# A change to a kernel

A Trainium2 kernel in raw Bass for eight cores. Each change is traced through the code before it is run; then its result is given, and at the end why.

## The inputs

From the reference program:

~~~python
D_MODEL = 1024
BATCH = 1
SEQ = 256
DEPTH = 1
MIX_WIDTH = D_MODEL
FOURIER_WIDTH = D_MODEL // 4
FOURIER_GROUPS = 4
FOURIER_GROUP_DIM = FOURIER_WIDTH // FOURIER_GROUPS
ATTN_WIDTH = MIX_WIDTH - FOURIER_WIDTH
HEAD_DIM = 64
ATTN_HEADS = ATTN_WIDTH // HEAD_DIM
IN_PROJ_WIDTH = FOURIER_WIDTH + 3 * ATTN_WIDTH
DILATED_BRANCHES = ((128, 1), (512, 4), (2048, 16))
Q_BLOCK = 128
ROPE_THETA = 10000.0
NEG_INF = -1e30
PEER_N_KEYS = 128
PEER_N_EXPERTS = PEER_N_KEYS * PEER_N_KEYS
PEER_HEADS = 8
PEER_KEY_DIM = 128
PEER_HALF = PEER_KEY_DIM // 2
PEER_TOPK = 16
TOKEN_CHUNK = 128
LN_EPS = 1e-5
DEEPNORM_ALPHA = (2.0 * DEPTH) ** 0.25
DEEPNORM_BETA = (8.0 * DEPTH) ** -0.25
kernel_name = "hymba_fnet_longnet_peer_encoder"
_drawn_inputs = setup_inputs
def setup_inputs(seed: int = 0) -> dict:
    key = jax.random.key(seed)
    ks = jax.random.split(key, 18)
    d = D_MODEL
    x = _normal(ks[0], (BATCH, SEQ, d), 1.0)
    c = _normal(ks[1], (BATCH, d), 1.0)
    positions = (jnp.arange(SEQ, dtype=jnp.int32)[None, :]
                 + jax.random.randint(ks[2], (BATCH, 1), 0, 1024, dtype=jnp.int32))
    w_ada = _normal(ks[3], (DEPTH, d, 6 * d), 0.2 * d ** -0.5)
    b_ada = _normal(ks[4], (DEPTH, 6 * d), 0.01)
    w_in = _normal(ks[5], (DEPTH, d, IN_PROJ_WIDTH), d ** -0.5)
    b_in = _normal(ks[6], (DEPTH, IN_PROJ_WIDTH), 0.01)
    w_fourier = _normal(ks[7], (DEPTH, FOURIER_GROUPS, FOURIER_GROUP_DIM, FOURIER_GROUP_DIM), FOURIER_GROUP_DIM ** -0.5)
    w_out = _normal(ks[8], (DEPTH, MIX_WIDTH, d), DEEPNORM_BETA * MIX_WIDTH ** -0.5)
    b_out = _normal(ks[9], (DEPTH, d), 0.01)
    ln1_gain = 1.0 + _normal(ks[10], (DEPTH, d), 0.02)
    ln1_bias = _normal(ks[11], (DEPTH, d), 0.02)
    w_peer_q = _normal(ks[12], (DEPTH, d, PEER_HEADS * PEER_KEY_DIM), d ** -0.5)
    peer_subkeys = _normal(ks[13], (DEPTH, PEER_HEADS, 2, PEER_N_KEYS, PEER_HALF), PEER_HALF ** -0.5)
    peer_u = _normal(ks[14], (DEPTH, PEER_N_EXPERTS, d), d ** -0.5)
    peer_v = _normal(ks[15], (DEPTH, PEER_N_EXPERTS, d), DEEPNORM_BETA)
    ln2_gain = 1.0 + _normal(ks[16], (DEPTH, d), 0.02)
    ln2_bias = _normal(ks[17], (DEPTH, d), 0.02)
    return {"x": x, "c": c, "positions": positions,
            "w_ada": w_ada, "b_ada": b_ada, "w_in": w_in, "b_in": b_in,
            "w_fourier": w_fourier, "w_out": w_out, "b_out": b_out,
            "ln1_gain": ln1_gain, "ln1_bias": ln1_bias,
            "w_peer_q": w_peer_q, "peer_subkeys": peer_subkeys,
            "peer_u": peer_u, "peer_v": peer_v,
            "ln2_gain": ln2_gain, "ln2_bias": ln2_bias}
def setup_inputs(seed=0):
    import zlib
    import numpy as np
    out = dict(_drawn_inputs(seed))
    spreads = {}
    factors = {'b_in': 3.024, 'ln2_gain': 2.86, 'ln2_bias': 2.874}
    for name, (base, spread) in spreads.items():
        noise = np.random.default_rng([zlib.crc32(name.encode()), seed]).standard_normal(out[name].shape)
        drawn = base * np.exp(spread * noise) if base else spread * noise
        out[name] = __import__('jax').numpy.asarray(drawn.astype(out[name].dtype))
    for name, factor in factors.items():
        out[name] = (out[name] * factor).astype(out[name].dtype)
    return out
~~~

## The kernel

This version passes the check below. Parts that the changes do not touch are left out, as marked.

~~~python
import math
import numpy as np
import concourse.bass as bass
from concourse import mybir
from contextlib import ExitStack
NCORES = 8
D, S = 1024, 256
KD = D // 128
OWN = S // NCORES
NJ = 128 // OWN
QC = D // NJ
FW, AW, NH, HD = 256, 768, 12, 64
NI = NH // NJ
NEXP, NK, PH, TOPK = 16384, 128, 8, 16
ALPHA = 2.0 ** 0.25
EPS = 1e-5
HEAD = [[2 * j, (8, 10, 9, 11)[j], 2 * j + 1] for j in range(NJ)]
WK, WV, WQ, WF, WEND = 0, AW, 2 * AW, 3 * AW, 3 * AW + FW
PITCH = 4096 + 256
WIN_PITCH, X_PITCH = 2 * WEND + 256, 2 * D + 256
T_MASK, T_SEQ, T_SUM, T_FREQ, T_IOTA, T_END = 0, 64, 192, 256, 288, 304
R_GAIN1, R_BIAS1, R_GAIN2, R_BIAS2, R_END = (n * QC for n in range(5))
R_GATE1, R_BOUT, R_GATE2, R_SPREAD = (n * QC for n in range(4))
R_OPEN_END = R_SPREAD + 128
M_C, M_SCALE1, M_SHIFT1, M_SCALE2, M_SHIFT2, M_VALUE, M_END = 0, 8, 16, 24, 32, 40, 46
K_TABLE, K_WF, K_CHAN, K_SMALL, K_POS, K_END = 0, 304, 432, 560, 608, 616
SLOTS = 9
GATHERS = 2 * TOPK
IDS_AT = (0, 1, 8, 16, 17, 24)
LATE = 2
SPLIT, HALF = 3, QC // 2
KEEP = {**{n: (512, 512) for n in range(GATHERS - 8, GATHERS - 3)}, GATHERS - 3: (512,)}
KEEP_LAST = 256
LOW_DVE = 512
def peer_encoder(nc, x, pack, rows, open_rows, in_bias, ada1, win, wmid, skt,
                 peer_uv, out):
    f32, f32r, i32, u32 = mybir.dt.float32, mybir.dt.float32r, mybir.dt.int32, mybir.dt.uint32
    ALU, ACT, AX = mybir.AluOpType, mybir.ActivationFunctionType, mybir.AxisListType
    with ExitStack() as ctx:
        base = (nc.sbuf_base + 63) // 64 * 64
        top = [0]
        def at(name, word, n, dt=f32):
            return nc.alloc_sbuf_tensor_at(name, [128, n], dt, offset=base + 4 * word)
        def new(name, n, dt=f32):
            top[0] += (n + 7) // 8 * 8
            return at(name, top[0] - (n + 7) // 8 * 8, n, dt)
        def sem(name):
            return ctx.enter_context(nc.semaphore(name))
        SLOT = [9216 * (n // 2) + 4096 * (n % 2) for n in range(8)]
        top[0] = 36864
        piece = [at(f"slot{n}", SLOT[n], 4096 + 1024 * (n % 2)) for n in range(8)]
        experts = at("experts", SLOT[4], SLOTS * 2 * D)
        STAGE = SLOT[7]
        rows4 = at("rows4", STAGE, R_END + NI * HD)
        bias_row = at("bias_row", STAGE + 1216, AW + FW)
        win_hi = [at(f"win_hi{q}", SLOT[2 * q], 2 * 2 * AW, f32r) for q in range(4)]
        win_lo = [at(f"win_lo{q}", SLOT[2 * q + 1], 2 * WEND, f32r) for q in range(4)]
        R1, R2, R3 = top[0], top[0] + 2048, top[0] + 4096
        top[0] += 6144
        hn = at("hn", R1, 2048)
        keys = at("keys", R1, 2 * AW)
        skT = at("skT", R1, PH * NK)
        hnT = at("hnT", R2, KD * S)
        keyT = at("keyT", R2, 6 * S)
        hT_hi = at("hT_hi", R3, KD * S, f32r)
        hT_lo = at("hT_lo", R2, KD * S, f32r)
        vals = at("vals", R3, 2 * AW)
        h2x = at("h2x", R3, KD * 128)
        prob, probT = new("prob", NI * S), new("probT", NI * S)
        wsel = at("wsel", top[0] - 2 * NI * S, GATHERS * OWN)
        mod2 = at("mod2", top[0] - 2 * NI * S, 2 * QC)
        acc, rope_w = at("acc", top[0] - 2 * NI * S, 512), at("rope_w", top[0] - 2 * NI * S + 512, 192)
        rowq, row_open = new("rowq", R_END), new("row_open", R_OPEN_END)
        xqs, x1, gate1, gate2, tq, hq = (new(n, QC) for n in ("xqs", "x1", "gate1", "gate2", "tq", "hq"))
        ht = at("ht", top[0] - 5 * QC, 2 * 2 * S)
        qr = at("qr", top[0] - 5 * QC, 2 * NI * HD)
        gtn, gt = new("gtn", KD * 64), new("gt", KD * 64)
        cands = at("cands", top[0] - 512, 512)
        mixT, h2T, qpT = new("mixT", KD * OWN), new("h2T", KD * OWN), new("qpT", 2 * 128)
        wcs_mask = new("wcs_mask", 512)
        wcs, mask = wcs_mask[:, 0:256], wcs_mask[:, 256:512]
        ident_t, same_t, group_t = new("ident", 128), new("same", 128), new("group", NJ)
        qz = new("qz", NH * OWN)
        packed = new("packed", K_END)
        const, smalls = packed[:, K_TABLE:K_TABLE + T_END], packed[:, K_SMALL:K_SMALL + M_END]
        wf, chans = packed[:, K_WF:K_WF + 128], packed[:, K_CHAN:K_CHAN + 128]
        poss = packed[:, K_POS:K_POS + 3].bitcast(i32)
        ones = new("ones", 128)
        csil, csilr = new("csil", 8), new("csilr", KD * OWN)
        modc, modc2 = new("modc", 16), new("modc2", 16)
        posf = new("posf", 3)
        rope_t = new("rope_t", 96)
        rope_cs = new("rope_cs", 192)
        stat, stat4 = new("stat", 16), new("stat4", 12 * NJ)
        eps = new("eps", 2)
        smax, ssum = new("smax", 6), new("ssum", 6)
        zt = new("zt", 128)
        subx = at("subx", R2, 512)
        candx = at("candx", R2 + 512, 256)
        onehot = at("onehot", R2 + 768, 256)
        cand8 = at("cand8", R2 + 1024, 64)
        sv, tv = new("sv", 64), new("tv", 32)
        si, tpos = new("si", 64, u32), new("tpos", 32, u32)
        sif, places = new("sif", 64), new("places", 16, u32)
        key_id, ids, lead = new("key_id", 16), new("ids", 32, i32), new("lead", 2)
        late_ids = new("late_ids", 3 * LATE, i32)
        gate, gsum, dots, act_w = new("gate", 32), new("gsum", 4), new("dots", 32), new("act_w", 32)
        assert base + 4 * top[0] <= 229376, top[0]
        PS = ctx.enter_context(nc.psum_tensor("PS", [128, 4096], f32))
        SCORE, PROBT = (7, 2, 5), (4, 1, 3)
        FLIP = (2, 5, 6, 7)
        SUB = ((0, 6), (1, 7))
        def bank(n, a=0, b=512):
            return PS[:, 512 * n + a:512 * n + b]
        group4 = group_t[:, :]
        stat_own, stat_quads = (a.rearrange("p (j b) -> p j b", j=NJ) for a in (stat4[:, 0:6 * NJ], bank(5, 0, 6 * NJ)))
        halves_own = stat4[:, :].rearrange("p (j b) -> p j b", j=NJ)
        halves_quads = bank(5, 0, 12 * NJ)
        ident = ident_t[:, :]
        maskT = const[:, T_MASK:T_MASK + 64].rearrange("p (t n) -> p t n", t=2)
        seq = const[:, T_SEQ:T_SEQ + 128].rearrange("p (t n) -> p t n", t=2)
        seq_sum = const[:, T_SUM:T_SUM + 64]
        same_token = same_t[:, :]
        sel4 = row_open[0:4, R_SPREAD:R_OPEN_END]
        own = same_t[:, 0:OWN]
        freq = const[:, T_FREQ:T_FREQ + 32]
        iota16 = const[:, T_IOTA:T_IOTA + 16]
        hn3 = hn[:, :].rearrange("p (t d) -> p t d", t=2)
        hnT3 = hnT[:, :].rearrange("p (k t) -> p k t", k=KD)
        ht4 = ht[:, :].rearrange("p (b k t) -> p b k t", b=2, k=2)
        hT_hi3 = hT_hi[:, :].rearrange("p (k t) -> p k t", k=KD)
        hT_lo3 = hT_lo[:, :].rearrange("p (k t) -> p k t", k=KD)
        hi3 = [w[:, :].rearrange("p (k n) -> p k n", k=2) for w in win_hi]
        lo3 = [w[:, :].rearrange("p (k n) -> p k n", k=2) for w in win_lo]
        gtn3 = gtn[:, :].rearrange("p (k n) -> p k n", k=KD)
        gt3 = gt[:, :].rearrange("p (k n) -> p k n", k=KD)
        csilr3 = csilr[:, :].rearrange("p (k t) -> p k t", k=KD)
        keys3 = keys[:, :].rearrange("p (t n) -> p t n", t=2)
        keyT3 = keyT[:, :].rearrange("p (n t) -> p n t", n=6)
        vals3 = vals[:, :].rearrange("p (t n) -> p t n", t=2)
        prob3 = prob[:, :].rearrange("p (i k) -> p i k", i=NI)
        probT4 = probT[:, :].rearrange("p (i k q) -> p i k q", i=NI, k=2)
        mixT3 = mixT[:, :].rearrange("p (k t) -> p k t", k=KD)
        h2T4 = h2T[:, :].rearrange("p (b j t) -> p b j t", b=2, j=NJ)
        qz3 = qz[:, :].rearrange("p (i n) -> p i n", i=NI)
        wcs4 = wcs.rearrange("p (n c m) -> p n c m", n=2, c=2)
        skT3 = skT[:, :].rearrange("p (h k) -> p h k", h=PH)
        rope_cs4 = rope_cs[:, :].rearrange("p (a t f) -> p a t f", a=2, t=3)
        rope_w4 = rope_w[:, :].rearrange("p (a t f) -> p a t f", a=2, t=3)
        wsel3 = wsel[:, :].rearrange("p (n t) -> p n t", n=GATHERS)
        def row(n):
            return rowq[:, n:n + QC]
        def expert(n):
            return experts[:, 2 * D * (n % SLOTS):2 * D * (n % SLOTS + 1)]
        def expert_u(n):
            return expert(n)[:, 0:D]
        def expert_v(n):
            return expert(n)[:, D:2 * D]
        def expert_in(eng, n):
            eng.wait_ge(in_expert[n % SLOTS], 16 * (n // SLOTS + 1))
        ADA, WIN = [0, 2, 4, 6], [1, 3, 5, 7]
        OUT, GATE1, SCALE2, SHIFT2, GATE2, PEERQ = 8, 10, 12, 14, 16, 18
        ada3 = [piece[n][:, :].rearrange("p (k n) -> p k n", k=KD) for n in ADA]
        win3 = [piece[n][:, :].rearrange("p (k n) -> p k n", k=2) for n in WIN]
        def mid3(n):
            return piece[n % 8][:, 0:4096].rearrange("p (k n) -> p k n", k=4)
        pe_xq, xq_ok = sem("pe_xq"), sem("xq_ok")
        in_x, in_pack, in_rows, in_open = sem("in_x"), sem("in_pack"), sem("in_rows"), sem("in_open")
        ones_pool, ident_ok, same_ok = sem("ones_pool"), sem("ident_ok"), sem("same_ok")
        in_sk, in_bias_row = sem("in_sk"), sem("in_bias_row")
        in_piece = [sem(f"in_piece{n}") for n in range(20)]
        in_half = [sem(f"in_half{n}") for n in range(5)]
        in_expert = [sem(f"in_expert{n}") for n in range(SLOTS)]
        in_late_v = [[sem(f"in_late_v{n}_{h}") for n in range(LATE)] for h in range(2)]
        stored = sem("stored")
        ones_ok, qz_zero, csil_ok, csilr_ok = sem("ones_ok"), sem("qz_zero"), sem("csil_ok"), sem("csilr_ok")
        pe_rows, rows_ok, hn_ok, pe_hnT, hnT_ok = (
            sem("pe_rows"), sem("rows_ok"), sem("hn_ok"), sem("pe_hnT"), sem("hnT_ok"))
        pe_gt, gtn_ok, pe_wcs, wcs_ok = sem("pe_gt"), sem("gtn_ok"), sem("pe_wcs"), sem("wcs_ok")
        whi_ok, wlo_dve, wlo_pool, hth_ok, htl_ok = (
            sem("whi_ok"), sem("wlo_dve"), sem("wlo_pool"), sem("hth_ok"), sem("htl_ok"))
        var_ok, root_ok, ang_ok, sin_ok = sem("var_ok"), sem("root_ok"), sem("ang_ok"), sem("sin_ok")
        acc_ok, pe_mod, mod_ok, hT_dve, hT_act, gt_ok = (
            sem("acc_ok"), sem("pe_mod"), sem("mod_ok"), sem("hT_dve"), sem("hT_act"), sem("gt_ok"))
        pe_q, pe_k, pe_v, pe_win = sem("pe_q"), sem("pe_k"), sem("pe_v"), sem("pe_win")
        rope_q, rope_k, pe_qT, qz_ok, pe_kT, kT_dve, kT_act, v_ok, zt_ok = (
            sem("rope_q"), sem("rope_k"), sem("pe_qT"), sem("qz_ok"), sem("pe_kT"), sem("kT_dve"),
            sem("kT_act"), sem("v_ok"), sem("zt_ok"))
        pe_score, smax_ok, exp_ok, norm_ok, pe_pT, pT_ok = (
            sem("pe_score"), sem("smax_ok"), sem("exp_ok"), sem("norm_ok"), sem("pe_pT"), sem("pT_ok"))
        pe_av, pe_mixa, mixa_ok, mix_ok, pe_z = (
            sem("pe_av"), sem("pe_mixa"), sem("mixa_ok"), sem("mix_ok"), sem("pe_z"))
        pe_gate, pe_mod2, mod2_ok, pe_mod2T, modc2_ok = (
            sem("pe_gate"), sem("pe_mod2"), sem("mod2_ok"), sem("pe_mod2T"), sem("modc2_ok"))
        h2x_ok = sem("h2x_ok")
        ms_ok, pe_stats, hq_ok, pe_hqT, h2T_ok = (
            sem("ms_ok"), sem("pe_stats"), sem("hq_ok"), sem("pe_hqT"), sem("h2T_ok"))
        pe_q2, q2_ok, pe_qpT, qpT_ok, pe_sub, pe_hrep = (
            sem("pe_q2"), sem("q2_ok"), sem("pe_qpT"), sem("qpT_ok"), sem("pe_sub"), sem("pe_hrep"))
        ids_ok, late_ok, topv_ok, gexp_ok, dot_ok, gelu_ok, wsel_ok, pe_y = (
            sem("ids_ok"), sem("late_ok"), sem("topv_ok"), sem("gexp_ok"), sem("dot_ok"), sem("gelu_ok"), sem("wsel_ok"), sem("pe_y"))
        pe_late, final_ok = sem("pe_late"), sem("final_ok")
        dve_chain, topk_chain, pool_chain = sem("dve_chain"), sem("topk_chain"), sem("pool_chain")
        block = ctx.enter_context(nc.Block())
        @block.sync
        def _(sp):
            sp.dma_start(hn[0:32, :], x[0:32, 0:2 * D]).then_inc(in_x, 16)
            sp.dma_start(hn[32:128, :], x[32:128, 0:2 * D]).then_inc(in_x, 16)
            sp.dma_start(packed[:, :], pack).then_inc(in_pack, 16)
            for n in (*range(16), PEERQ, PEERQ + 1, GATE2, GATE2 + 1):
                slot = piece[n % 8]
                if n == 7:
                    sp.wait_ge(pe_wcs, 1)
                if n in (8, 10, 12, 14):
                    sp.wait_ge(pe_win, (n - 8) // 2 + 1)
                if n == PEERQ:
                    sp.wait_ge(pe_gate, 1)
                if n == GATE2:
                    sp.wait_ge(pe_z, 1)
                if n in ADA:
                    sp.dma_start(slot[:, :], ada1[n // 2, :, 0:4096]).then_inc(in_piece[n], 16)
                elif n in WIN:
                    sp.dma_start(slot[:, 0:WEND], win[n // 2, :, 0:WEND]).then_inc(in_half[n // 2], 16)
                    sp.dma_start(slot[:, WEND:], win[n // 2, :, WEND:2 * WEND]).then_inc(in_piece[n], 16)
                elif n == PEERQ + 1:
                    sp.dma_start(slot[:, 0:2048], wmid[n - 8, :, 0:2048]).then_inc(in_half[4], 16)
                    sp.dma_start(slot[:, 2048:4096], wmid[n - 8, :, 2048:4096]).then_inc(in_piece[n], 16)
                else:
                    sp.dma_start(slot[:, 0:4096], wmid[n - 8, :, 0:4096]).then_inc(in_piece[n], 16)
                if n == PEERQ + 1:
                    sp.wait_ge(pe_kT, 4)
                    sp.dma_start(skT[:, :], skt).then_inc(in_sk, 16)
            sp.wait_ge(final_ok, 1)
            sp.dma_start(out, hq[:, :]).then_inc(stored, 16)
            sp.wait_ge(stored, 16)
        @block.gpsimd
        def _(pool):
# ... lines 238 to 243 left out
            def link(ins):
                count[0] += 1
                ins.then_inc(pool_chain, 1)
                pool.wait_ge(pool_chain, count[0])
# ... lines 248 to 253 left out
            TURN = 2.0 * math.pi
# ... lines 255 to 257 left out
            ROUND = 12582912.0
# ... lines 259 to 271 left out
            for q in range(4):
                for kk in range(2):
                    pool.wait_ge(whi_ok, 2 * q + kk + 1)
                    c = slice(LOW_DVE, 2 * AW)
                    pool.tensor_tensor(lo3[q][:, kk, c], win3[q][:, kk, c], hi3[q][:, kk, c].bitcast(f32),
                                       ALU.subtract).then_inc(wlo_pool, 1)
            for n in range(GATHERS - LATE):
                if n in IDS_AT:
                    pool.wait_ge(ids_ok, IDS_AT.index(n) + 1)
                if n >= SLOTS:
                    pool.wait_ge(pe_y, n - SLOTS + 1)
                pool.indirect_dma_start(expert(n), None, peer_uv,
                                        bass.IndirectOffsetOnAxis(ap=ids[:, n:n + 1], axis=0))\
# ... lines 285 to 288 left out
            for i in range(LATE):
                n = GATHERS - LATE + i
                pool.wait_ge(pe_y, n - SLOTS + 1)
                pool.indirect_dma_start(expert_u(n), None, half_rows,
                                        bass.IndirectOffsetOnAxis(ap=late_ids[:, i:i + 1], axis=0))\
                    .then_inc(in_expert[n % SLOTS], 16)
            for h in range(2):
                for i in range(LATE):
                    c = (1 + h) * LATE + i
                    pool.indirect_dma_start(expert_v(GATHERS - LATE + i)[:, D // 2 * h:D // 2 * h + D // 2], None,
                                            quarter_rows,
                                            bass.IndirectOffsetOnAxis(ap=late_ids[:, c:c + 1], axis=0))\
                        .then_inc(in_late_v[h][i], 16)
        @block.scalar
        def _(act):
# ... lines 304 to 308 left out
            act.wait_ge(pe_xq, 1)
            act.activation(xqs[:, :], bank(5, 0, QC), ACT.Copy).then_inc(xq_ok, 1)
            roots = [0]
            def root():
                roots[0] += 1
                act.wait_ge(var_ok, roots[0])
                act.activation(stat[:, 14:15], stat[:, 13:14], ACT.Sqrt, bias=eps[:, 0:1]).then_inc(root_ok, 1)
            root()
            root()
            act.wait_ge(pe_rows, 1)
            act.activation(rowq[:, :], PS[:, 3072:3072 + R_END], ACT.Copy).then_inc(rows_ok, 1)
            for b in range(4):
                act.wait_ge(pe_hnT, b + 1)
                act.activation(hnT3[:, 2 * b:2 * b + 2, :], bank(FLIP[b]).rearrange("p (k t) -> p k t", k=2),
                               ACT.Copy).then_inc(hnT_ok, 1)
            act.wait_ge(pe_wcs, 1)
            act.activation(wcs_mask[:, :], bank(5), ACT.Copy).then_inc(wcs_ok, 1)
            def upper_weights(q, kk):
                act.wait_ge(acc_ok, q + 1)
                act.wait_ge(*((in_half[q], 16) if kk == 0 else (in_piece[WIN[q]], 16)))
                act.activation(hi3[q][:, kk, :], win3[q][:, kk, 0:2 * AW], ACT.Copy).then_inc(whi_ok, 1)
            for q in range(4):
                k = 2 * q + 1
# ... lines 332 to 339 left out
                act.wait_ge(hT_dve, q + 1)
                act.activation(hT_hi3[:, 2 * q:2 * q + 2, :], ht4[:, q % 2, :, :], ACT.Copy).then_inc(hth_ok, 1)
                if q == 0:
                    act.wait_ge(pe_gt, 1)
                    act.activation(gtn[:, :], bank(2), ACT.Copy).then_inc(gtn_ok, 1)
                upper_weights(q, 1)
                if q == 0:
# ... lines 347 to 349 left out
            act.wait_ge(qz_zero, 1)
            act.activation(qz3[0:64, 0, :], bank(7, 0, 128)[0:64, :], ACT.Copy)
            act.activation(qz3[64:128, 1, 64:128], bank(7, 64, 128)[64:128, :], ACT.Copy)
            act.activation(qz3[0:64, 1, 0:64], bank(7, 128, 192)[0:64, :], ACT.Copy)
            act.activation(qz3[64:128, 2, :], bank(7, 128, 256)[64:128, :], ACT.Copy).then_inc(qz_ok, 1)
            act.activation(eps[:, 1:2], eps[:, 0:1], ACT.Exp)
            act.wait_ge(pe_v, 1)
            for t in range(2):
                act.wait_ge(rope_k, t + 1)
                act.activation(vals3[:, t, :], PS[:, 1536 * t + AW:1536 * t + 2 * AW], ACT.Copy).then_inc(v_ok, 1)
            act.wait_ge(pe_win, 4)
            act.activation(zt[:, :], bank(6, 192, 320), ACT.Copy).then_inc(zt_ok, 1)
            act.wait_ge(pe_kT, 3)
            act.activation(keyT3[:, 2:4, :], bank(6).rearrange("p (n t) -> p n t", n=2), ACT.Copy).then_inc(kT_act, 1)
            for i in range(NI):
                act.wait_ge(smax_ok, i + 1)
                act.activation(prob3[:, i, :], prob3[:, i, :], ACT.Exp, bias=smax[:, 3 + i:4 + i],
                               accum_out=ssum[:, i:i + 1]).then_inc(exp_ok, 1)
            act.wait_ge(pe_mixa, 1)
            act.activation(mixT3[:, 0:2, :], bank(6, 0, 64).rearrange("p (k t) -> p k t", k=2), ACT.Copy)\
                .then_inc(mixa_ok, 1)
            for i in range(NI):
                act.wait_ge(pe_pT, i + 1)
                act.activation(probT4[:, i, :, :], bank(PROBT[i], 0, S).rearrange("p (k q) -> p k q", k=2), ACT.Copy)\
                    .then_inc(pT_ok, 1)
            act.activation(eps[:, 1:2], eps[:, 0:1], ACT.Sqrt)
            root()
            root()
            act.wait_ge(pe_mod2, 1)
            act.activation(mod2[:, :], bank(2), ACT.Copy).then_inc(mod2_ok, 1)
            act.wait_ge(h2T_ok, 1)
            act.activation(h2x[:, :].rearrange("p (n j t) -> p n j t", n=KD, j=NJ),
                           h2T[:, :].rearrange("p (n t) -> p n t", n=KD).unsqueeze(2)
                           .to_broadcast([128, KD, NJ, OWN]), ACT.Copy).then_inc(h2x_ok, 1)
            act.wait_ge(pe_q2, 1)
            act.activation(tq[:, :], bank(2, 0, QC), ACT.Copy).then_inc(q2_ok, 1)
            act.wait_ge(pe_qpT, 1)
            act.activation(qpT[:, :], bank(4, 0, 256), ACT.Copy).then_inc(qpT_ok, 1)
            for b in range(2):
                act.wait_ge(topv_ok, b + 1)
                act.activation(gate[:, 16 * b:16 * b + 16], gate[:, 16 * b:16 * b + 16], ACT.Exp,
                               accum_out=gsum[:, b:b + 1]).then_inc(gexp_ok, 1)
            for n in range(GATHERS):
                act.wait_ge(dot_ok, n + 1)
                act.activation(act_w[:, n:n + 1], dots[:, n:n + 1], ACT.Gelu).then_inc(gelu_ok, 1)
            act.activation(eps[:, 1:2], eps[:, 0:1], ACT.Sqrt)
            root()
        @block.vector
        def _(dve):
            count = {}
            def link(ins, signal=None):
                s = dve_chain if signal is None else signal
                count[id(s)] = count.get(id(s), 0) + 1
                ins.then_inc(s, 1)
                dve.wait_ge(s, count[id(s)])
            roots, means = [0], [0]
            def inverse_root():
                roots[0] += 1
                dve.wait_ge(root_ok, roots[0])
                link(dve.reciprocal(stat[:, 15:16], stat[:, 14:15]))
            def normalise_tile(t):
                for n in range(2):
                    link(dve.bn_stats(stat[:, 6 * n:6 * n + 6], hn3[:, t, 512 * n:512 * n + 512]))
                link(dve.bn_aggr(stat[:, 12:14], stat[:, 0:12].rearrange("p (a b) -> p a b", a=2)), var_ok)
                inverse_root()
                if t == 0:
                    dve.wait_ge(pe_xq, 1)
                link(dve.tensor_scalar(hn3[:, t, :], hn3[:, t, :], stat[:, 12:13], stat[:, 15:16],
                                       ALU.subtract, ALU.mult), hn_ok)
            def quad_statistics(src):
                link(dve.bn_stats(stat[:, 0:6], src))
                link(dve.tensor_tensor(stat_own, stat[:, 0:6].unsqueeze(1).to_broadcast([128, NJ, 6]),
                                       group4.unsqueeze(2).to_broadcast([128, NJ, 6]), ALU.mult), ms_ok)
                means[0] += 1
                dve.wait_ge(pe_stats, means[0])
                link(dve.bn_aggr(stat[:, 12:14], stat_quads), var_ok)
            def weigh(q):
                dve.wait_ge(in_piece[ADA[q]], 16)
                if q >= 1:
                    dve.wait_ge(pe_mod, q)
                w = ada3[q]
                link(dve.tensor_scalar(acc[:, :], w[:, 0, :], csil[:, 0:1], None, ALU.mult))
                for k in range(1, KD):
                    link(dve.scalar_tensor_tensor(acc[:, :], w[:, k, :], csil[:, k:k + 1], acc[:, :],
                                                  ALU.mult, ALU.add), acc_ok if k == KD - 1 else None)
            def lower_weights(q, kk):
                dve.wait_ge(whi_ok, 2 * q + kk + 1)
                c = slice(0, LOW_DVE)
                dve.tensor_tensor(lo3[q][:, kk, c], win3[q][:, kk, c], hi3[q][:, kk, c].bitcast(f32),
                                  ALU.subtract).then_inc(wlo_dve, 1)
            def rotate(src, dst, tmp, n, t):
                s3, d3 = (a.rearrange("p (n two f) -> p n two f", two=2, f=32) for a in (src, dst))
                t3 = tmp.rearrange("p (n two f) -> p n two f", two=2, f=32)
                cs, sn = (rope_cs4[:, a, t, :].unsqueeze(1).to_broadcast([128, n, 32]) for a in range(2))
                dve.tensor_tensor(t3[:, :, 0, :], s3[:, :, 1, :], sn, ALU.mult)
                dve.tensor_tensor(t3[:, :, 1, :], s3[:, :, 0, :], sn, ALU.mult)
                dve.tensor_tensor(d3[:, :, 0, :], s3[:, :, 0, :], cs, ALU.mult)
                link(dve.tensor_tensor(d3[:, :, 1, :], s3[:, :, 1, :], cs, ALU.mult))
                link(dve.tensor_tensor(d3[:, :, 0, :], d3[:, :, 0, :], t3[:, :, 0, :], ALU.subtract))
                return dve.tensor_tensor(d3[:, :, 1, :], d3[:, :, 1, :], t3[:, :, 1, :], ALU.add)
# ... lines 450 to 454 left out
            dve.wait_ge(csil_ok, 1)
            dve.tensor_copy(csilr3, csil[:, :].unsqueeze(2).to_broadcast([128, KD, OWN])).then_inc(csilr_ok, 1)
            dve.wait_ge(ident_ok, 1)
            dve.tensor_reduce(group_t[:, :], ident.rearrange("p (j t) -> p j t", j=NJ), AX.X, ALU.add)
            link(dve.tensor_reduce(own, ident.rearrange("p (j t) -> p t j", j=NJ), AX.X, ALU.add))
            link(dve.tensor_copy(same_t[:, OWN:].rearrange("p (j t) -> p j t", j=NJ - 1),
                                 own.unsqueeze(1).to_broadcast([128, NJ - 1, OWN])), same_ok)
            for q in range(4):
                weigh(q)
# ... lines 464 to 491 left out
            for t in range(2):
                link(rotate(PS[:, 1536 * t:1536 * t + AW], keys3[:, t, :], prob[:, :], NH, t), rope_k)
            for n, b, after in ((0, 0, 2), (4, 3, 4)):
                dve.wait_ge(pe_kT, after)
# ... lines 496 to 507 left out
            dve.tensor_tensor(mixT3[:, 2:8, :], bank(0, 0, 192).rearrange("p (k t) -> p k t", k=6),
                              smalls[:, M_VALUE:M_VALUE + 6].unsqueeze(2).to_broadcast([128, 6, OWN]),
                              ALU.add).then_inc(mix_ok, 1)
            dve.wait_ge(rows_ok, 1)
# ... lines 512 to 533 left out
            h2 = h2T[:, :].rearrange("p (n t) -> p n t", n=8)
            link(dve.tensor_tensor(h2, hqT, modc2[:, 0:8].unsqueeze(2).to_broadcast([128, 8, OWN]), ALU.mult))
            link(dve.tensor_tensor(h2, h2, modc2[:, 8:16].unsqueeze(2).to_broadcast([128, 8, OWN]), ALU.add), h2T_ok)
            done = [0]
            def signal(ins):
                done[0] += 1
                ins.then_inc(topk_chain, 1)
                return done[0]
            def each(op, lists, after):
                n = []
                for a, one in enumerate(lists):
                    if after:
                        dve.wait_ge(topk_chain, after[a])
                    n.append(signal(op(*one)))
                return n
            def first8(lists):
                n = each(lambda v, x, best, where: dve.max(best[:, 0:8], v), lists, None)
                n = each(lambda v, x, best, where: dve.max_index(where[:, 0:8], best[:, 0:8], v), lists, n)
                dve.wait_ge(topk_chain, n[-1])
            def next8(lists):
                n = each(lambda v, x, best, where: dve.match_replace(x, best[:, 0:8], v, -3.0e38), lists, None)
                n = each(lambda v, x, best, where: dve.max(best[:, 8:16], x), lists, n)
                n = each(lambda v, x, best, where: dve.max_index(where[:, 8:16], best[:, 8:16], x), lists, n)
                dve.wait_ge(topk_chain, n[-1])
            def sums(b, cand, width):
                n0 = 32 * b
                c3 = cand.rearrange("p (a b) -> p a b", a=width)
                link(dve.tensor_tensor(c3, sv[:, n0:n0 + width].unsqueeze(2).to_broadcast([128, width, width]),
                                       sv[:, n0 + 16:n0 + 16 + width].unsqueeze(1).to_broadcast([128, width, width]),
                                       ALU.add))
# ... lines 564 to 609 left out
            def dot(n):
                expert_in(dve, n)
                u = expert_u(n)
                dve.tensor_tensor_reduce(out=u, in0=u, in1=PS[:, 2048:3072], scale=1.0, scalar=0.0, op0=ALU.mult,
                                         op1=ALU.add, accum_out=dots[:, n:n + 1]).then_inc(dot_ok, 1)
            def select(n):
                dve.wait_ge(gelu_ok, n + 1)
                dve.tensor_scalar(wsel3[:, n, :], own, act_w[:, n:n + 1], gate[:, n:n + 1], ALU.mult, ALU.mult)\
                    .then_inc(wsel_ok, 1)
            for n in range(GATHERS - LATE):
                if n == 4:
# ... lines 621 to 624 left out
                select(n)
            dve.wait_ge(pe_y, GATHERS - SPLIT)
            link(dve.tensor_tensor(hq[:, :], bank(2, 0, QC), gate2[:, :], ALU.mult))
            link(dve.tensor_tensor(x1[:, :], x1[:, :], hq[:, :], ALU.add))
# ... lines 629 to 633 left out
            for h in range(2):
                c = slice(HALF * h, HALF * h + HALF)
                dve.wait_ge(pe_late, h + 1)
                link(dve.tensor_tensor(hq[:, c], bank(h, 0, HALF), gate2[:, c], ALU.mult))
                link(dve.tensor_tensor(x1[:, c], x1[:, c], hq[:, c], ALU.add))
# ... lines 639 to 645 left out
            dve.scalar_tensor_tensor(hq[:, :], x1[:, :], stat[:, 15:16], row(R_BIAS2), ALU.mult, ALU.add)\
                .then_inc(final_ok, 1)
        @block.tensor
        def _(pe):
            mm = pe.matmul
            def flip(dst, src):
                return pe.transpose(dst, src, ident)
            def quad(n, a=0, j=0):
                return PS[32 * j:32 * j + 32, 512 * n + a:512 * n + a + QC]
            pe.wait_ge(ones_ok, 1)
# ... lines 656 to 691 left out
            for h0 in (0, 64):
                for n in range(2):
                    for c in range(2):
                        mm(PS[h0:h0 + 64, 2560 + 128 * n + 64 * c:2624 + 128 * n + 64 * c],
                           chans[h0:h0 + 64, 64 * c:64 * c + 64], wf[h0:h0 + 64, 64 * n:64 * n + 64],
                           start=True, stop=True)
            for j in range(NJ):
                for t in range(2):
                    last = mm(PS[32 * j:32 * j + 32, 2816 + 128 * t:2944 + 128 * t], maskT[:, t, :], ident,
                              start=True, stop=True)
            last.then_inc(pe_wcs, 1)
            def mod_columns(q):
                pe.wait_ge(acc_ok, q + 1)
                for a in range(4):
                    last = mm(bank(7, 4 * q + a, 4 * q + a + 1), acc[:, 128 * a:128 * a + 128], ones[:, 0:1],
                              start=True, stop=True)
                last.then_inc(pe_mod, 1)
            mod_columns(0)
            for k in range(KD):
                for t in range(2):
                    last = mm(bank(2, 64 * k, 64 * k + 64), hn3[:, t, 128 * k:128 * k + 128], seq[:, t, :],
                              start=t == 0, stop=t == 1)
            last.then_inc(pe_gt, 1)
            for q in range(4):
                w, end = win3[q], q == 3
                def tokens(kk, ns):
                    for t in range(2):
                        for n in ns:
                            tok, c = slice(128 * t, 128 * t + 128), slice(512 * n, 512 * n + 512)
                            k = 2 * q + kk
                            products = ((hT_hi3, hi3[q]), (hT_hi3, lo3[q]), (hT_lo3, hi3[q]))
                            for i, (h, weights) in enumerate(products):
                                last = mm(bank(3 * t + n), h[:, k, tok], weights[:, kk, c],
                                          start=n == 2 and k == 0 and i == 0, stop=k == KD - 1 and i == 2,
                                          skip_group_check=True)
                    return last
                for kk in range(2):
# ... lines 729 to 731 left out
                    for j in range(NJ):
                        c0 = WQ + NI * HD * j
                        last = mm(PS[32 * j:32 * j + 32, 3072:3072 + NI * HD], ht4[:, q % 2, kk, 0:OWN],
                                  w[:, kk, c0:c0 + NI * HD], start=False, stop=end and kk == 1,
                                  skip_group_check=True)
                    if end and kk == 1:
# ... lines 738 to 760 left out
                for n in range(2):
                    for kk in range(2):
                        last = mm(bank(6, 192 + 64 * n, 256 + 64 * n), w[:, kk, WF + 128 * n:WF + 128 * n + 128],
                                  gt3[:, 2 * q + kk, :], start=False, stop=end and kk == 1, skip_group_check=True)
                last.then_inc(pe_win, 1)
            def quad_product(first, left, n, a, done=None, opening=None, chunks=range(KD), opened=False):
                if opening is not None:
                    mm(bank(n, a, a + QC), sel4, row_open[0:4, opening:opening + QC], start=True, stop=False,
                       skip_group_check=True)
                for k in chunks:
                    if k % 4 == 0:
                        pe.wait_ge(in_piece[first + k // 4], 16)
                    for j in range(NJ):
                        last = mm(quad(n, a, j), left(k), mid3(first + k // 4)[:, k % 4, QC * j:QC * j + QC],
                                  start=k == 0 and opening is None and not opened, stop=k == KD - 1,
                                  skip_group_check=True)
                if done is not None:
                    last.then_inc(done, 1)
            def by_cond(k):
                return csilr3[:, k, :]
            def key_pairs(pairs, b, tiles):
                for n in pairs:
                    for t in tiles:
                        last = flip(bank(b, (n % 2) * S + 128 * t, (n % 2) * S + 128 * t + 128),
                                    keys3[:, t, 128 * n:128 * n + 128])
                last.then_inc(pe_kT, 1)
# ... lines 787 to 801 left out
            for i in range(NI):
                for j in range(NJ):
                    c0 = 512 * SCORE[i]
                    last = mm(PS[32 * j:32 * j + 32, c0:c0 + S], qz3[:, i, 32 * j:32 * j + 32],
                              keyT3[:, HEAD[j][i] // 2, :], start=True, stop=True)
                last.then_inc(pe_score, 1)
            for n in range(2):
                for c in range(2):
                    for h0 in (0, 64):
                        last = mm(PS[h0:h0 + 64, 3072 + 32 * n:3104 + 32 * n], wcs4[h0:h0 + 64, n, c, :],
                                  zt[h0:h0 + 64, 64 * n + 32 * c:64 * n + 32 * c + 32], start=c == 0, stop=c == 1)
            last.then_inc(pe_mixa, 1)
            quad_product(GATE1, by_cond, 1, QC, pe_gate, chunks=range(4, KD))
            for i in range(NI):
# ... lines 816 to 818 left out
                last.then_inc(pe_pT, 1)
            mm(bank(5, QC, 2 * QC), sel4, row_open[0:4, R_BOUT:R_BOUT + QC], start=True, stop=False,
               skip_group_check=True)
            for i in range(NI):
                pe.wait_ge(pT_ok, i + 1)
                for j in range(NJ):
                    h = HEAD[j][i]
                    p0, c0 = 64 * (h % 2), 32 * (h // 2)
                    for k in range(2):
                        last = mm(PS[p0:p0 + 64, c0:c0 + 32], vals3[:, k, HD * h:HD * h + HD],
                                  probT4[:, i, k, 32 * j:32 * j + 32], start=k == 0, stop=k == 1)
            last.then_inc(pe_av, 1)
# ... lines 831 to 833 left out
            def stats_of_quads(n):
                pe.wait_ge(ms_ok, n)
                pe.wait_ge(same_ok, 1)
                mm(stat_quads, same_token, stat_own, start=True, stop=True).then_inc(pe_stats, 1)
            quad_product(SCALE2, by_cond, 2, 0, chunks=range(3))
            stats_of_quads(1)
# ... lines 840 to 851 left out
            for k in range(KD):
# ... lines 853 to 856 left out
                for j in range(NJ):
                    last = mm(quad(2, 0, j), h2T4[:, k % 2, k // 2, :],
                              mid3(PEERQ + k // 4)[:, k % 4, QC * j:QC * j + QC], start=k == 0, stop=k == KD - 1)
            last.then_inc(pe_q2, 1)
            pe.wait_ge(q2_ok, 1)
            for b in range(2):
                last = flip(bank(4, 128 * b, 128 * b + 128), tq[:, 128 * b:128 * b + 128])
            last.then_inc(pe_qpT, 1)
            pe.wait_ge(qpT_ok, 1)
            pe.wait_ge(in_sk, 16)
            for b in range(2):
                for s in range(2):
                    for j in range(NJ):
                        c0 = 512 * SUB[b][s]
                        last = mm(PS[32 * j:32 * j + 32, c0:c0 + NK],
                                  qpT[64 * s:64 * s + 64, 128 * b + 32 * j:128 * b + 32 * j + 32],
                                  skT3[64 * s:64 * s + 64, 2 * j + b, :], start=True, stop=True)
                last.then_inc(pe_sub, 1)
            pe.wait_ge(h2x_ok, 1)
            for k in range(KD):
                n = 4 * (k % 2) + k // 2
                last = flip(PS[:, 2048 + 128 * k:2048 + 128 * k + 128], h2x[:, 128 * n:128 * n + 128])
            last.then_inc(pe_hrep, 1)
            quad_product(GATE2, by_cond, 3, 0, pe_gate, R_GATE2)
            def keep_at_work(widths):
                for width in widths:
                    mm(bank(7, 0, width), ident, packed[:, 0:width], start=True, stop=True)
            for n in range(GATHERS - SPLIT):
                pe.wait_ge(wsel_ok, n + 1)
                expert_in(pe, n)
                v = expert_v(n).rearrange("p (h j c) -> p h j c", h=2, j=NJ)
                for j in range(NJ):
                    last = mm(quad(2, 0, j).rearrange("p (h c) -> p h c", h=2), wsel3[:, n, :], v[:, :, j, :],
                              start=n == 0, stop=n == GATHERS - SPLIT - 1)
                last.then_inc(pe_y, 1)
                keep_at_work(KEEP.get(n, ()))
            def half_product(n, h):
                for j in range(NJ):
                    c0 = D // 2 * h + HALF * j
                    last = mm(PS[32 * j:32 * j + 32, 512 * h:512 * h + HALF], wsel3[:, n, :], expert_v(n)[:, c0:c0 + HALF],
                              start=n == GATHERS - SPLIT, stop=n == GATHERS - 1)
                return last
            n = GATHERS - SPLIT
            pe.wait_ge(wsel_ok, n + 1)
            expert_in(pe, n)
            half_product(n, 0)
            half_product(n, 1).then_inc(pe_y, 1)
            keep_at_work(KEEP[n])
            for h in range(2):
                for i in range(LATE):
                    n = GATHERS - LATE + i
                    pe.wait_ge(wsel_ok, n + 1)
                    pe.wait_ge(in_late_v[h][i], 16)
                    last = half_product(n, h)
                last.then_inc(pe_late, 1)
            keep_at_work((KEEP_LAST,))
            pe.wait_ge(ms_ok, 3)
            mm(halves_quads, same_token, stat4[:, :], start=True, stop=True).then_inc(pe_stats, 1)
def constant_table(core):
    tab = np.zeros((128, T_END), np.float64)
    token = (OWN * core + np.arange(S)) % S
    own = OWN * core + np.arange(OWN)
    off = token[None, :] - own[:, None]
    n = np.zeros(off.shape)
    for window, dil in ((128, 1), (512, 4), (2048, 16)):
        n += (off % dil == 0) & (np.abs(off) <= window // 2)
    mask = np.where(n > 0, np.log(np.maximum(n, 1)), -1e30) * HD ** 0.5
    tab[:, T_MASK:T_MASK + 64] = mask.reshape(OWN, 2, 128).transpose(2, 1, 0).reshape(128, 64)
    ang = 2 * np.pi * ((token[:, None] * (OWN * core + np.arange(OWN))[None, :]) % S) / S
    both = np.concatenate([np.cos(ang), -np.sin(ang)], 1) / math.sqrt(S * HD)
    tab[:, T_SEQ:T_SEQ + 128] = both.reshape(2, 128, 64).transpose(1, 0, 2).reshape(128, 128)
# ... lines 928 to 931 left out
def channel_table():
    c = np.arange(64)
    ang = 2 * np.pi * (np.outer(c, c) % 64) / 64
    return np.tile(np.concatenate([np.cos(ang), np.sin(ang)], 1), (2, 1)).astype(np.float32)
def kernel(x, c, positions, w_ada, b_ada, w_in, b_in, w_fourier, w_out, b_out, ln1_gain, ln1_bias, w_peer_q,
# ... lines 937 to 944 left out
    def columns(v):
        return v.reshape(KD, 128).T
    def pairs(v):
        return v.reshape(NJ, 2, 128).transpose(2, 1, 0).reshape(128, KD)
# ... lines 949 to 953 left out
    rows = np.ascontiguousarray(np.concatenate(
        [v.reshape(NJ, QC) for v in (ln1_gain[0], ln1_bias[0], ln2_gain[0], ln2_bias[0])] +
        [bin_[q_order].reshape(NJ, NI * HD)], 1))
    spread = np.float32(np.arange(NJ)[:, None] == np.arange(128)[None, :] // OWN)
    open_rows = np.ascontiguousarray(np.concatenate(
        [v.reshape(NJ, QC) for v in (bada[2 * D:3 * D], b_out[0], bada[5 * D:6 * D])] + [spread], 1))
# ... lines 960 to 975 left out
    for core in range(NCORES):
        token = (OWN * core + np.arange(S)) % S
        own = slice(OWN * core, OWN * core + OWN)
        xr = np.ascontiguousarray(x[0][token].reshape(2, 128, D).transpose(1, 0, 2)).reshape(128, 2 * D)
        xr = np.concatenate([xr, np.zeros((128, X_PITCH - 2 * D), np.float32)], 1)
        pos = np.ascontiguousarray(np.concatenate(
            [positions[0][token].reshape(2, 128).T, np.tile(positions[0, own], NJ)[:, None]], 1))
# ... lines 983 to 988 left out
        in_maps.append({"x": xr, "pack": pack, **shared})
    nc = bacc.Bacc("TRN2", target_bir_lowering=False, num_devices=NCORES)
    names = ["x", "pack", "rows", "open_rows", "in_bias", "ada1", "win", "wmid", "skt", "peer_uv"]
    args = [nc.dram_tensor(n, in_maps[0][n].shape, mybir.dt.from_np(in_maps[0][n].dtype), kind="ExternalInput").ap()
            for n in names]
    out = nc.dram_tensor("out", (128, QC), mybir.dt.float32, kind="ExternalOutput").ap()
    peer_encoder(nc, *args, out)
    r = run_bass_kernel_spmd(nc, in_maps, core_ids=list(range(NCORES)))
    parts = [r.results[n]["out"].reshape(NJ, OWN, QC).transpose(1, 0, 2).reshape(OWN, D) for n in range(NCORES)]
    return np.concatenate(parts, 0)[None]
~~~

## The check

Each version is built for the chip and then run in the instruction-level simulator with its race detector on. The run must end, and the outputs must be finite and agree with the reference within bounds. A version can fail by a data race, a semaphore race, a deadlock, NaN or inf, wrong values, a read of memory that it has not written, or a refusal by the build. The simulator fills memory that was never written with NaN and refuses most reads of bytes that still belong to an earlier tile. The race detector takes semaphore waits and drains, with what follows from them, as order. Queue order serves between TensorE's matmuls and transposes, except in the row-tile case below; on another engine it does not order a compute instruction's write after an earlier compute instruction's read, whatever the distance. It also counts as data races, when nothing orders them, two engines on one PSUM bank and 32-partition quadrant, reads included; two matmuls from different row tiles of one tiling mode into one bank and quadrant; and two Pool instructions in which different Q7 cores both read or both write the same 16 partitions, the cores being counted from each operand's start partition. A wait on an engine's compute instruction covers its earlier compute instructions. Most reads of SBUF or PSUM bytes last written under another tensor's name are refused, padding included.

## Change 1, to the kernel above

~~~diff
--- before.py
+++ after.py
@@ -29,7 +29,8 @@
 IDS_AT = (0, 1, 8, 16, 17, 24)
 LATE = 2
 SPLIT, HALF = 3, QC // 2
-KEEP = {**{n: (512, 512) for n in range(GATHERS - 8, GATHERS - 3)}, GATHERS - 3: (512,)}
+WIDE = GATHERS - 6
+KEEP = {**{n: (512, 512) for n in range(WIDE, GATHERS - 3)}, GATHERS - 3: (512,)}
 KEEP_LAST = 256
 LOW_DVE = 512
 def peer_encoder(nc, x, pack, rows, open_rows, in_bias, ada1, win, wmid, skt,
@@ -99,6 +100,7 @@
         candx = at("candx", R2 + 512, 256)
         onehot = at("onehot", R2 + 768, 256)
         cand8 = at("cand8", R2 + 1024, 64)
+        wide_sum = at("wide_sum", R2, D)
         sv, tv = new("sv", 64), new("tv", 32)
         si, tpos = new("si", 64, u32), new("tpos", 32, u32)
         sif, places = new("sif", 64), new("places", 16, u32)
@@ -148,6 +150,8 @@
         rope_cs4 = rope_cs[:, :].rearrange("p (a t f) -> p a t f", a=2, t=3)
         rope_w4 = rope_w[:, :].rearrange("p (a t f) -> p a t f", a=2, t=3)
         wsel3 = wsel[:, :].rearrange("p (n t) -> p n t", n=GATHERS)
+        wide_banks = PS[0:OWN, 3072:4096]
+        wide4 = wide_sum[0:OWN, :].rearrange("p (h j c) -> p h j c", h=2, j=NJ)
         def row(n):
             return rowq[:, n:n + QC]
         def expert(n):
@@ -199,7 +203,7 @@
             sem("pe_q2"), sem("q2_ok"), sem("pe_qpT"), sem("qpT_ok"), sem("pe_sub"), sem("pe_hrep"))
         ids_ok, late_ok, topv_ok, gexp_ok, dot_ok, gelu_ok, wsel_ok, pe_y = (
             sem("ids_ok"), sem("late_ok"), sem("topv_ok"), sem("gexp_ok"), sem("dot_ok"), sem("gelu_ok"), sem("wsel_ok"), sem("pe_y"))
-        pe_late, final_ok = sem("pe_late"), sem("final_ok")
+        pe_late, wide_ok, final_ok = sem("pe_late"), sem("wide_ok"), sem("final_ok")
         dve_chain, topk_chain, pool_chain = sem("dve_chain"), sem("topk_chain"), sem("pool_chain")
         block = ctx.enter_context(nc.Block())
         @block.sync
@@ -392,6 +396,9 @@
             for n in range(GATHERS):
                 act.wait_ge(dot_ok, n + 1)
                 act.activation(act_w[:, n:n + 1], dots[:, n:n + 1], ACT.Gelu).then_inc(gelu_ok, 1)
+                if n == WIDE:
+                    act.wait_ge(pe_y, WIDE)
+                    act.activation(wide_sum[0:OWN, :], wide_banks, ACT.Copy).then_inc(wide_ok, 1)
             act.activation(eps[:, 1:2], eps[:, 0:1], ACT.Sqrt)
             root()
         @block.vector
@@ -881,13 +888,25 @@
             def keep_at_work(widths):
                 for width in widths:
                     mm(bank(7, 0, width), ident, packed[:, 0:width], start=True, stop=True)
-            for n in range(GATHERS - SPLIT):
+            for n in range(WIDE):
+                pe.wait_ge(wsel_ok, n + 1)
+                expert_in(pe, n)
+                for h in range(2):
+                    last = mm(wide_banks[:, 512 * h:512 * h + 512], wsel3[:, n, :],
+                              expert_v(n)[:, 512 * h:512 * h + 512], start=n == 0, stop=n == WIDE - 1)
+                last.then_inc(pe_y, 1)
+            for n in range(WIDE, GATHERS - SPLIT):
                 pe.wait_ge(wsel_ok, n + 1)
                 expert_in(pe, n)
                 v = expert_v(n).rearrange("p (h j c) -> p h j c", h=2, j=NJ)
                 for j in range(NJ):
                     last = mm(quad(2, 0, j).rearrange("p (h c) -> p h c", h=2), wsel3[:, n, :], v[:, :, j, :],
-                              start=n == 0, stop=n == GATHERS - SPLIT - 1)
+                              start=n == WIDE, stop=n == GATHERS - SPLIT - 1)
+                if n == WIDE + 1:
+                    pe.wait_ge(wide_ok, 1)
+                    for j in range(NJ):
+                        mm(quad(2, 0, j).rearrange("p (h c) -> p h c", h=2), ident[0:OWN, 0:OWN], wide4[:, :, j, :],
+                           start=False, stop=False)
                 last.then_inc(pe_y, 1)
                 keep_at_work(KEEP.get(n, ()))
             def half_product(n, h):
~~~

### Trace

1. The diff, in order.
   - Constants: WIDE = 32 - 6 = 26. KEEP now has (512, 512) for n = 26, 27, 28 and (512,) for n = 29.
   - `wide_sum` is a new name at R2, 1024 words, over `subx`, `candx`, `onehot` and older R2 tenants.
   - `wide_banks` is PS[0:32, 3072:4096], so banks 6 and 7, quadrant 0. `wide4` views `wide_sum` as [32, 2, 4, 128].
   - A semaphore `wide_ok` is added.
   - ScalarE: after Gelu 26 it waits `pe_y` >= 26, copies `wide_banks` to `wide_sum` and increments `wide_ok`.
   - TensorE: experts 0..25 accumulate into banks 6 and 7; 26..28 stay in bank 2. After the n = 27 products it waits `wide_ok` and adds the identity products of `wide4` into bank 2.

2. Shapes of the wide products. `wsel3[:, n, :]` is [128, 32], the moving operand is [128, 512] and the output is [32, 512] fp32, which is exactly one bank for each h. Start is at n = 0 and stop at n = 25, once per bank, so the two groups sit in different banks and cannot clear each other's bits. The operands are legal.

3. Does the column layout survive? The old products took v as (h, j, c) with c = 128 and sent block j to quadrant j. The wide form keeps the natural order, column 512h + 128j + c, and `wide4[:, :, j, :]` picks the same block. Token t sits in partition t, and `ident[0:32, 0:32]` moves it to 32j + t of `quad(2, 0, j)`. Both sides have 32 partitions and 2 x 128 columns. The values agree with the old arrangement, provided the sums in banks 6 and 7 are intact when copied.

4. Accumulation in bank 2. n = 26 has start true for each j, and each j is its own quadrant, so the four starts do not disturb one another. n = 27 adds, the identity products add with start false, n = 28 adds with stop. The Trainium skill's PSUM page makes the later products add where the bit was set, and n = 26 set those of all 256 columns. The identity products have K = 32, all in row group 0, and the others K = 128: no pair from different row tiles of one tiling mode arises here.

5. `last` at n = 27 is still the final expert product, so `pe_y` = 28 does not cover the identity products. Who relies on that? DVE reads bank 2 after `dve.wait_ge(pe_y, GATHERS - SPLIT)`, value 29. That increment sits on the last product of n = 28, issued after the identity products, and matmuls complete in program order by the tensor engine page. The reader is covered.

6. Could the new waits form a cycle? ScalarE at n = 26 waits `pe_y` >= 26, signalled by PE at n = 25, which needs `wsel_ok` 26, hence Gelu 25, already issued ahead of it. PE at n = 27 waits `wide_ok`, which needs only that copy. The gathers wait `pe_y` n - 8: gather 26 needs 18 and late gather 30 needs 22. PE increments once per n, so the counts stay 1..29 and then 30. No cycle appears.

7. `wide_sum` bytes. ScalarE writes partitions 0..31, all 1024 columns, and PE reads exactly these after `pe.wait_ge(wide_ok, 1)`, so no foreign name is read. Before that, DVE used `subx`, `candx` and `onehot` there. ScalarE's copy stands behind `act.wait_ge(dot_ok, 27)`, which covers DVE's work ahead of dot 26. The lines around `if n == 4:` and lines 629 to 633 are left out, and no judgement is placed on them. SBUF grows by nothing, since `at` does not advance `top`.

8. Earlier use of banks 6 and 7. Sub-key scores were written there through `SUB = ((0, 6), (1, 7))`. The first wide product waits `wsel_ok` >= 1, covering DVE instructions up to select(0). The top-k lines that read the scores are partly left out, so whether every read precedes select(0) cannot be checked in full; the finding below does not need it.

9. Next, who else writes banks 6 and 7 from n = 26 on? `keep_at_work` does: `mm(bank(7, 0, width), ident, packed[:, 0:width], start=True, stop=True)`. It writes all 128 partitions of bank 7, so quadrant 0 of the wide sums (columns 512..1023) is among them. For n < 26 it is not called in the new first loop. In the second loop `keep_at_work(KEEP.get(n, ()))` runs at the end of each trip, and KEEP has 26 as a key.

10. Is the first of these ordered after ScalarE's read of bank 7? The trip n = 26 on PE:
    - `pe.wait_ge(wsel_ok, 27)`,
    - `expert_in(pe, 26)`, slot 26 % 9 = 8, count 48,
    - four products into bank 2, `pe_y` becomes 27,
    - two 512-column matmuls into bank 7.

    The condition `if n == WIDE + 1:` is false, so `pe.wait_ge(wide_ok, 1)` is not reached until n = 27, after the two bank 7 writes are queued.

11. Does `wsel_ok` 27 carry the order indirectly? select(26) on DVE waits `gelu_ok` >= 27, the increment on Gelu 26. On ScalarE that Gelu stands before the wide copy: Gelu 26, wait `pe_y` >= 26, copy. So `wsel_ok` 27 proves only that Gelu 26 is done, and the copy is later in ScalarE's stream. The gather semaphore comes from the Pool DMA and says nothing about the copy. Nothing PE has waited on by then follows it.

12. Is the opposite order, copy before keep, likely by timing at least? ScalarE's copy reads 1024 columns at 0.833 ns each, about 0.85 µs plus fixed cost, beginning shortly after Gelu 26. Meanwhile DVE does a 32-column select and PE four products with 256 columns, then writes bank 7. The intervals may well overlap, and the copy reads bank 7 in its second half. Even without overlap, ScalarE read against TensorE write on bank 7, quadrant 0 has no order. The PSUM page lists that pair on one bank and quadrant as a collision. If the keep matmul lands first, the copy takes rows of `packed` instead of expert sums.

13. Remaining keeps. At n = 27 the keep follows `wide_ok` in PE's stream, so it and those of n = 28, 29 and KEEP_LAST are ordered after the copy. The old range began at n = 24; starting it at WIDE leaves trip 26 uncovered. `half_product` uses banks 0 and 1 and `halves_quads` bank 5, clear of banks 6 and 7.

14. Weighing. Shapes, layout, flags, names and waits hold as far as printed lines show. The one fault is the pair of keep-warm matmuls of n = 26 into bank 7, unordered against ScalarE's wide copy of the same bank, quadrant and bytes. The missing order is certain from the code on every schedule, whereas wrong values need an unlucky one. The race detector is expected to report a PSUM data race first.

Verdict before the run: it fails with a data race (chance of passing: 4 in 100).

### Result

The version failed with a data race.

~~~text
PsumBankConflict: PSUM bank conflict (core 0): PE WRITE(PS) and the earlier Activation READ(PS) both use PSUM bank 7, partitions 0-31, and nothing orders them: the earlier instruction is Activation instruction #84 and engine PE is only synchronized with Activation instructions through #83.
Prior Instruction I-575 : ACT Activation wait:S[pe_y]>=26 out=[dt.float32@wide_sum_123_set:[[1024, 32], [1, 1024]]] in=[dt.float32@PS_set+3072:[[4096, 32], [1, 1024]], 0, 1, 0] func=ActivationFunctionType.Copy  update:S[wide_ok]++1
Current Instruction I-1989 :  PE Matmult out=[dt.float32@PS_set+3584:[[4096, 128], [1, 512]]] in=[dt.float32@packed_104_set:[[616, 128], [1, 512]], dt.float32@ident_100_set:[[128, 128], [1, 128]]] start_tensor_calc=True stop_tensor_calc=True tile_size=(128, 128) tile_position=(0, 0) 
~~~

## Trying a fix

Steps 9 to 11 already found this fault: I-575, Activation instruction #84, is the wide copy, and I-1989 is a keep-warm matmul of trip 26 into bank 7. Being synchronized through #83 gives PE only Gelu 26. Starting KEEP at WIDE + 1 leaves every keep behind `wide_ok`.

~~~diff
--- before.py
+++ after.py
@@ -31,5 +31,5 @@
 SPLIT, HALF = 3, QC // 2
 WIDE = GATHERS - 6
-KEEP = {**{n: (512, 512) for n in range(WIDE, GATHERS - 3)}, GATHERS - 3: (512,)}
+KEEP = {**{n: (512, 512) for n in range(WIDE + 1, GATHERS - 3)}, GATHERS - 3: (512,)}
 KEEP_LAST = 256
 LOW_DVE = 512
~~~

Trip 26 now writes only bank 2, and the first keep comes in trip 27 after `pe.wait_ge(wide_ok, 1)`, so ScalarE's copy of bank 7 has finished. No semaphore count, wait or space total changes, and keep results are never read. The remaining risk is a fault hidden behind the first, in the 32-row identity products or the sums in bank 2; their shapes, flags and final reader hold on the printed lines. Chance of passing: 92 in 100.

The patched version passed the check.

The run confirms that no keep stands unordered against the wide copy any more; the patched version was not run on a chip. The patch cures the fault and adds no wait. It gives up the two keep-warm matmuls of trip 26, which the change had kept. Another place would be `pe.wait_ge(wide_ok, 1)` ahead of `keep_at_work` in trip 26: that saves them but makes PE wait a trip sooner.

## Why change 1 failed

The rule is in the check and the Trainium skill's PSUM page: a ScalarE read and a TensorE write may not meet on one bank and quadrant. Before the change the keeps were harmless, as far as printed: expert sums lay in banks 0, 1 and 2, and no printed line reads bank 7 that late. On a chip (not run) overlap raises a collision, mostly with wrong data, and an early keep replaces the sums in bank 7.

The trace in hindsight. Steps 9 to 11 decided it, and they hold.

Step 8 stayed open because top-k lines are left out. The failing run reached the copy, and the patched version the end, with no further conflict reported on banks 6 and 7, which settles that doubt for the simulator only. The overlap in time that step 12 estimates was not shown: the message gives missing order, with the read earlier, and not values. Step 7 rested partly on left-out lines and named no fault there.

To carry over. When accumulation moves to other PSUM banks, list every later write into those banks, warm-up matmuls included, and check that each one in a quadrant that another engine reads is ordered after that read, through the semaphore of the read or of a later compute instruction or drain of that engine, or through what follows from them. A wait that reaches only an earlier instruction of the reader's engine does not order it.
